# A change to a kernel

A Trainium2 kernel in Tile for eight cores. Each change is traced through the code before it is run; then its result is given, and at the end why.

## The inputs

From the reference program:

~~~python
D_MODEL = 1024
BATCH = 1
SEQ = 1024
DEPTH = 1
N_MIXERS = 3
RMS_EPS = 1e-6
BLOCK = 128
NEG = -1e30
SWA_HEAD_DIM = 64
SWA_HEADS = D_MODEL // SWA_HEAD_DIM
SWA_KV_HEADS = SWA_HEADS // 8
SWA_GROUP = SWA_HEADS // SWA_KV_HEADS
WINDOW = 128
SB_HEAD_DIM = 64
SB_HEADS = D_MODEL // SB_HEAD_DIM
RET_QK_DIM = 256
RET_HEADS = D_MODEL // RET_QK_DIM
RET_V_DIM = 2 * RET_QK_DIM
D_FF = 4 * D_MODEL
N_A = len(range(0, DEPTH, N_MIXERS))
N_B = len(range(1, DEPTH, N_MIXERS))
N_C = len(range(2, DEPTH, N_MIXERS))
kernel_name = "hybrid_swa_stickbreak_retnet_trunk"
_drawn_inputs = setup_float32
def setup_float32(seed: int = 0) -> dict:
    key = jax.random.key(0)
    ks = jax.random.split(key, 16)
    def dense(k, shape):
        return jax.random.normal(k, shape, jnp.float32) * (shape[-2] ** -0.5)
    def gain(k, shape):
        return 1.0 + 0.02 * jax.random.normal(k, shape, jnp.float32)
    swa_qkv_dim = (SWA_HEADS + 2 * SWA_KV_HEADS) * SWA_HEAD_DIM
    ret_in_dim = 2 * RET_HEADS * RET_QK_DIM + 2 * RET_HEADS * RET_V_DIM
    return {
        "x": jax.random.normal(ks[0], (BATCH, SEQ, D_MODEL), jnp.float32),
        "attn_norm": gain(ks[1], (DEPTH, D_MODEL)),
        "mlp_norm": gain(ks[2], (DEPTH, D_MODEL)),
        "final_norm": gain(ks[3], (D_MODEL,)),
        "swa_w_qkv": dense(ks[4], (N_A, D_MODEL, swa_qkv_dim)),
        "swa_sinks": 0.5 * jax.random.normal(ks[5], (N_A, SWA_HEADS), jnp.float32),
        "swa_w_o": dense(ks[6], (N_A, SWA_HEADS * SWA_HEAD_DIM, D_MODEL)),
        "sb_w_qkv": dense(ks[7], (N_B, D_MODEL, 3 * SB_HEADS * SB_HEAD_DIM)),
        "sb_w_o": dense(ks[8], (N_B, SB_HEADS * SB_HEAD_DIM, D_MODEL)),
        "ret_w_in": dense(ks[9], (N_C, D_MODEL, ret_in_dim)),
        "ret_w_o": dense(ks[10], (N_C, RET_HEADS * RET_V_DIM, D_MODEL)),
        "mlp_w_up": dense(ks[11], (DEPTH, D_MODEL, D_FF)),
        "mlp_w_down": dense(ks[12], (DEPTH, D_FF, D_MODEL)),
    }
def setup_float32(seed=0):
    import zlib
    import numpy as np
    out = dict(_drawn_inputs(seed))
    spreads = {}
    factors = {'attn_norm': 5.903, 'mlp_norm': 8.462, 'final_norm': 26.979, 'swa_sinks': 82.082}
    for name, (base, spread) in spreads.items():
        noise = np.random.default_rng([zlib.crc32(name.encode()), seed]).standard_normal(out[name].shape)
        drawn = base * np.exp(spread * noise) if base else spread * noise
        out[name] = __import__('jax').numpy.asarray(drawn.astype(out[name].dtype))
    for name, factor in factors.items():
        out[name] = (out[name] * factor).astype(out[name].dtype)
    return out
def setup_inputs():
    return {k: jnp.asarray(v).astype(jnp.bfloat16) for k, v in setup_float32(0).items()}
~~~

## The kernel

This version passes the check below.

~~~python
import numpy as np
import concourse.bass as bass
import concourse.tile as tile
from concourse import mybir
from concourse.masks import make_identity
F32 = mybir.dt.float32
BF = mybir.dt.bfloat16
HF = mybir.dt.float16
ACT = mybir.ActivationFunctionType
ALU = mybir.AluOpType
BIG = 1e30
EPS = 1e-6
def input_shard_spec():
    return {}
def kernel(tc, ins, outs):
    nc = tc.nc
    x, out = ins["x"], outs[0]
    pid = nc.sync.partition_id()
    pid_a = nc.scalar.partition_id()
    tbl = np.zeros((8, 128, 1), np.float32)
    tbl[0] = -BIG
    flag_d = nc.inline_tensor(tbl.reshape(8 * 128, 1), name="first_block_flag")
    with (
        tc.tile_pool(name="w", bufs=1) as wp,
        tc.tile_pool(name="sb", bufs=1) as sb,
        tc.tile_pool(name="wk", bufs=3) as wk,
        tc.tile_pool(name="ps", bufs=2, space=bass.MemoryType.PSUM) as ps,
    ):
        xo = sb.tile([128, 1024], BF, name="xo")
        xp = sb.tile([128, 1024], BF, name="xp")
        nc.sync.dma_start(out=xo[:], in_=x[0, bass.ds(pid * 128, 128), :])
        nc.scalar.dma_start(out=xp[:], in_=x[0, bass.ds(((pid_a + 7) % 8) * 128, 128), :])
        flag = sb.tile([128, 1], F32, name="flag")
        nc.scalar.dma_start(out=flag[:], in_=flag_d[bass.ds(pid_a * 128, 128), :])
        gA = sb.tile([128, 8], BF, name="gA")
        gM = sb.tile([128, 8], BF, name="gM")
        nc.scalar.dma_start(out=gA[:], in_=ins["attn_norm"][0, :].rearrange("(k p) -> p k", p=128))
        nc.scalar.dma_start(out=gM[:], in_=ins["mlp_norm"][0, :].rearrange("(k p) -> p k", p=128))
        gF = sb.tile([128, 1024], BF, name="gF")
        nc.scalar.dma_start(out=gF[:], in_=ins["final_norm"][:].rearrange("(o d) -> o d", o=1).to_broadcast([128, 1024]))
        snk = sb.tile([128, 16], BF, name="snk")
        nc.scalar.dma_start(out=snk[:], in_=ins["swa_sinks"][0:1, :].to_broadcast([128, 16]))
        wqkv = wp.tile([128, 8, 1280], BF, name="wqkv")
        wq_d = ins["swa_w_qkv"][0].rearrange("(k p) n -> p k n", p=128)
        nc.sync.dma_start(out=wqkv[:, :, 1024:1280], in_=wq_d[:, :, 1024:1280])
        for j in range(4):
            nc.sync.dma_start(out=wqkv[:, :, 256 * j:256 * j + 256], in_=wq_d[:, :, 256 * j:256 * j + 256])
        wo = wp.tile([128, 8, 1024], BF, name="wo")
        nc.sync.dma_start(out=wo[:], in_=ins["swa_w_o"][0].rearrange("(k p) n -> p k n", p=128))
        wup_d = ins["mlp_w_up"][0].rearrange("(k p) n -> p k n", p=128)
        wdn_d = ins["mlp_w_down"][0].rearrange("(k p) n -> p k n", p=128)
        ident = sb.tile([128, 128], BF, name="ident")
        make_identity(nc, ident[:])
        idh = sb.tile([128, 128], HF, name="idh")
        nc.vector.tensor_copy(out=idh[:], in_=ident[:])
        dist = sb.tile([128, 256], F32, name="dist")
        nc.gpsimd.iota(dist[:], pattern=[[-1, 256]], base=128, channel_multiplier=1, allow_small_or_imprecise_dtypes=True)
        nc.gpsimd.affine_select(out=dist[:], in_=dist[:], pattern=[[-1, 256]], base=128, channel_multiplier=1, compare_op=ALU.is_ge, fill=BIG * 1e4)
        nc.gpsimd.affine_select(out=dist[:], in_=dist[:], pattern=[[1, 256]], base=-1, channel_multiplier=-1, compare_op=ALU.is_ge, fill=BIG * 1e4)
        nb = sb.tile([128, 16, 256], F32, name="nb")
        for h in range(16):
            s = float(2.0 ** (-8.0 * (h + 1) / 16))
            nc.vector.tensor_scalar(out=nb[:, h, 0:128], in0=dist[:, 0:128], scalar1=-s, scalar2=flag[:, 0:1], op0=ALU.mult, op1=ALU.add)
            nc.vector.tensor_scalar(out=nb[:, h, 128:256], in0=dist[:, 128:256], scalar1=-s, scalar2=None, op0=ALU.mult)
        nsnk = sb.tile([128, 16], F32, name="nsnk")
        nc.vector.tensor_scalar(out=nsnk[:], in0=snk[:], scalar1=-1.0, scalar2=None, op0=ALU.mult)
        gAf = sb.tile([128, 8], F32, name="gAf")
        nc.vector.tensor_copy(out=gAf[:], in_=gA[:])
        gMf = sb.tile([128, 8], F32, name="gMf")
        nc.vector.tensor_copy(out=gMf[:], in_=gM[:])
        mh = sb.tile([128, 1], F32, name="mh")
        nc.vector.memset(mh[:], -0.5)
        def rstd(ss, name):
            v = sb.tile([128, 1], F32, name=name + "v")
            nc.vector.tensor_scalar(out=v[:], in0=ss, scalar1=1.0 / 1024, scalar2=EPS, op0=ALU.mult, op1=ALU.add)
            r = sb.tile([128, 1], F32, name=name + "r")
            nc.gpsimd.tensor_tensor(out=r[:], in0=v[:], in1=mh[:], op=ALU.pow)
            return r
        xT = sb.tile([128, 8, 256], HF, name="xT")
        for b, xt in ((1, xo), (0, xp)):
            junk = wk.tile([128, 1024], BF, name="junk")
            ss = sb.tile([128, 1], F32, name=f"ss{b}")
            nc.scalar.activation(out=junk[:], in_=xt[:], func=ACT.Square, accum_out=ss[:])
            r = rstd(ss[:], f"x{b}")
            u = wk.tile([128, 1024], HF, name="u")
            nc.vector.tensor_scalar(out=u[:], in0=xt[:], scalar1=r[:, 0:1], scalar2=None, op0=ALU.mult)
            pt = ps.tile([128, 8, 128], HF, name="tp")
            for k in range(8):
                nc.tensor.transpose(pt[:, k, :], u[:, 128 * k:128 * k + 128], idh[:])
            nc.vector.tensor_tensor(out=xT[:, :, 128 * b:128 * b + 128], in0=pt[:], in1=gAf[:].rearrange("p (k o) -> p k o", o=1).to_broadcast([128, 8, 128]), op=ALU.mult)
        kT = sb.tile([128, 2, 2, 256], HF, name="kT")
        nc.gpsimd.memset(kT[:], 0.0)
        pk = ps.tile([128, 256], F32, name="mm")
        for k in range(8):
            nc.tensor.matmul(pk[:], lhsT=wqkv[:, k, 1024:1152], rhs=xT[:, k, :], start=(k == 0), stop=(k == 7))
        for kv in range(2):
            for par in range(2):
                nc.scalar.copy(out=kT[64 * par:64 * par + 64, kv, par, :], in_=pk[64 * kv:64 * kv + 64, :])
        vv = sb.tile([128, 2, 128], HF, name="vv")
        pv = ps.tile([128, 2, 128], F32, name="mm")
        for b in range(2):
            for k in range(8):
                nc.tensor.matmul(pv[:, b, :], lhsT=xT[:, k, 128 * b:128 * b + 128], rhs=wqkv[:, k, 1152:1280], start=(k == 0), stop=(k == 7))
        nc.vector.tensor_copy(out=vv[:], in_=pv[:])
        qT = sb.tile([128, 8, 128], HF, name="qT")
        nmx = sb.tile([128, 16], F32, name="nmx")
        lsum = sb.tile([128, 16], F32, name="lsum")
        es = sb.tile([128, 16], F32, name="es")
        rl = sb.tile([128, 16], F32, name="rl")
        o = sb.tile([128, 16, 64], HF, name="o")
        for g in range(4):
            pq = ps.tile([128, 2, 128], F32, name="mm")
            for j in range(2):
                c = 2 * g + j
                for k in range(8):
                    nc.tensor.matmul(pq[:, j, :], lhsT=wqkv[:, k, 128 * c:128 * c + 128], rhs=xT[:, k, 128:256], start=(k == 0), stop=(k == 7))
            nc.scalar.mul(out=qT[:, 2 * g:2 * g + 2, :], in_=pq[:], mul=0.125)
            kv = g // 2
            P = wk.tile([128, 4, 256], HF, name="P")
            for j in range(2):
                c = 2 * g + j
                pS = ps.tile([128, 2, 256], F32, name="S")
                nc.tensor.matmul(pS[:].rearrange("p a b -> p (a b)"), lhsT=qT[:, c, :], rhs=kT[:, kv].rearrange("p a b -> p (a b)"), start=True, stop=True)
                for par in range(2):
                    h = 2 * c + par
                    lg = wk.tile([128, 256], F32, name="lg")
                    nc.vector.tensor_tensor_reduce(out=lg[:], in0=nb[:, h, :], in1=pS[:, par, :], scale=-1.0, scalar=nsnk[:, h:h + 1], op0=ALU.add, op1=ALU.min, accum_out=nmx[:, h:h + 1])
                    nc.scalar.activation(out=P[:, 2 * j + par, :], in_=lg[:], func=ACT.Exp, scale=-1.0, bias=nmx[:, h:h + 1], accum_out=lsum[:, h:h + 1])
            hs = slice(4 * g, 4 * g + 4)
            dsk = wk.tile([128, 4], F32, name="dsk")
            nc.vector.tensor_tensor(out=dsk[:], in0=nmx[:, hs], in1=nsnk[:, hs], op=ALU.subtract)
            nc.scalar.activation(out=es[:, hs], in_=dsk[:], func=ACT.Exp)
            nc.vector.tensor_tensor(out=es[:, hs], in0=es[:, hs], in1=lsum[:, hs], op=ALU.add)
            nc.vector.reciprocal(out=rl[:, hs], in_=es[:, hs])
            pT = ps.tile([128, 4, 2, 128], HF, name="tp")
            for i in range(4):
                for b in range(2):
                    nc.tensor.transpose(pT[:, i, b, :], P[:, i, 128 * b:128 * b + 128], idh[:])
            PT = wk.tile([128, 4, 2, 128], HF, name="PT")
            if g % 2:
                nc.scalar.copy(out=PT[:], in_=pT[:])
            else:
                nc.vector.tensor_copy(out=PT[:], in_=pT[:])
            pO = ps.tile([128, 4, 64], F32, name="mm")
            for i in range(4):
                for b in range(2):
                    nc.tensor.matmul(pO[:, i, :], lhsT=PT[:, i, b, :], rhs=vv[:, b, 64 * kv:64 * kv + 64], start=(b == 0), stop=(b == 1))
            nc.vector.tensor_tensor(out=o[:, hs, :], in0=pO[:], in1=rl[:, hs].rearrange("p (k o) -> p k o", o=1).to_broadcast([128, 4, 64]), op=ALU.mult)
        of = o[:].rearrange("p h d -> p (h d)")
        pt = ps.tile([128, 8, 128], HF, name="tp")
        for k in range(8):
            nc.tensor.transpose(pt[:, k, :], of[:, 128 * k:128 * k + 128], idh[:])
        oT = sb.tile([128, 8, 128], HF, name="oT")
        nc.vector.tensor_copy(out=oT[:], in_=pt[:])
        h = sb.tile([128, 1024], F32, name="h")
        hb = sb.tile([128, 1024], BF, name="hb")
        for n in range(2):
            pw = ps.tile([128, 512], F32, name="S")
            for k in range(8):
                nc.tensor.matmul(pw[:], lhsT=oT[:, k, :], rhs=wo[:, k, 512 * n:512 * n + 512], start=(k == 0), stop=(k == 7))
            nc.vector.tensor_tensor(out=h[:, 512 * n:512 * n + 512], in0=pw[:], in1=xo[:, 512 * n:512 * n + 512], op=ALU.add)
            nc.scalar.copy(out=hb[:, 512 * n:512 * n + 512], in_=h[:, 512 * n:512 * n + 512])
        junk = wk.tile([128, 1024], BF, name="junk")
        ssh = sb.tile([128, 1], F32, name="ssh")
        nc.scalar.activation(out=junk[:], in_=h[:], func=ACT.Square, accum_out=ssh[:])
        rh = rstd(ssh[:], "h")
        rh2 = sb.tile([128, 1], F32, name="rh2")
        nc.vector.tensor_tensor(out=rh2[:], in0=rh[:], in1=rh[:], op=ALU.mult)
        pt = ps.tile([128, 8, 128], BF, name="tp")
        for k in range(8):
            nc.tensor.transpose(pt[:, k, :], hb[:, 128 * k:128 * k + 128], ident[:])
        hT = sb.tile([128, 8, 128], BF, name="hT")
        nc.vector.tensor_tensor(out=hT[:], in0=pt[:], in1=gMf[:].rearrange("p (k o) -> p k o", o=1).to_broadcast([128, 8, 128]), op=ALU.mult)
        aT = sb.tile([128, 32, 128], BF, name="aT")
        for fc in range(8):
            wu = wk.tile([128, 8, 512], BF, name="wu")
            nc.sync.dma_start(out=wu[:], in_=wup_d[:, :, 512 * fc:512 * fc + 512])
            pu = ps.tile([128, 4, 128], F32, name="mm")
            for f in range(4):
                for k in range(8):
                    nc.tensor.matmul(pu[:, f, :], lhsT=wu[:, k, 128 * f:128 * f + 128], rhs=hT[:, k, :], start=(k == 0), stop=(k == 7))
            a1 = wk.tile([128, 4, 128], BF, name="a1")
            nc.scalar.activation(out=a1[:], in_=pu[:], func=ACT.Relu)
            nc.vector.tensor_tensor(out=aT[:, 4 * fc:4 * fc + 4, :], in0=a1[:], in1=a1[:], op=ALU.mult)
        pd = [ps.tile([128, 512], F32, name="S") for _ in range(2)]
        for fc in range(8):
            wd = wk.tile([128, 4, 1024], BF, name="wd")
            nc.sync.dma_start(out=wd[:], in_=wdn_d[:, 4 * fc:4 * fc + 4, :])
            for f in range(4):
                for n in range(2):
                    kk = 4 * fc + f
                    nc.tensor.matmul(pd[n][:], lhsT=aT[:, kk, :], rhs=wd[:, f, 512 * n:512 * n + 512], start=(kk == 0), stop=(kk == 31))
        y = sb.tile([128, 1024], F32, name="y")
        ssy = sb.tile([128, 2], F32, name="ssy")
        for n in range(2):
            nc.vector.scalar_tensor_tensor(out=y[:, 512 * n:512 * n + 512], in0=pd[n][:], scalar=rh2[:, 0:1], in1=h[:, 512 * n:512 * n + 512], op0=ALU.mult, op1=ALU.add)
            junk = wk.tile([128, 1024], BF, name="junk")
            nc.scalar.activation(out=junk[:, 0:512], in_=y[:, 512 * n:512 * n + 512], func=ACT.Square, accum_out=ssy[:, n:n + 1])
        sst = sb.tile([128, 1], F32, name="sst")
        nc.vector.tensor_tensor(out=sst[:], in0=ssy[:, 0:1], in1=ssy[:, 1:2], op=ALU.add)
        ry = rstd(sst[:], "y")
        mine = sb.tile([128, 1024], BF, name="mine")
        nc.vector.scalar_tensor_tensor(out=mine[:], in0=y[:], scalar=ry[:, 0:1], in1=gF[:], op0=ALU.mult, op1=ALU.mult)
        every = sb.tile([128, 8, 1024], BF, name="every")
        with tc.collective(replica_groups=[list(range(8))], shared_outs=[every[:]], sems=1) as cc:
            (recv,) = cc.sems
            cc.remote_dma_broadcast_einops(every[:], mine[:], remote_sem=recv, repeat="R p f -> S p R f")
            cc.wait_inc(recv, 16, acquire=[every[:]])
        nc.sync.dma_start(out=out[0].rearrange("(r p) f -> p r f", p=128), in_=every[:])
~~~

## The check

Each version is built for the chip and then run in the instruction-level simulator with its race detector on. The run must end, and the outputs must be finite and agree with the reference within bounds. A version can fail by a data race, a semaphore race, a deadlock, NaN or inf, wrong values, a read of memory that it has not written, or a refusal by the build. The simulator fills memory that was never written with NaN and refuses most reads of bytes that still belong to an earlier tile. Tile gives a tile its slot at its first write; tiles of one tag take their slots in the order in which the code first writes them, while other ready work may be reordered; a deadlock over slots is found when the kernel is built. The race detector takes semaphore waits and drains, with what follows from them, as order. Queue order serves between TensorE's matmuls and transposes, except in the row-tile case below; on another engine it does not order a compute instruction's write after an earlier compute instruction's read, whatever the distance. It also counts as data races, when nothing orders them, two engines on one PSUM bank and 32-partition quadrant, reads included; two matmuls from different row tiles of one tiling mode into one bank and quadrant; and two Pool instructions in which different Q7 cores both read or both write the same 16 partitions, the cores being counted from each operand's start partition. A wait on an engine's compute instruction covers its earlier compute instructions. Most reads of SBUF or PSUM bytes last written under another tensor's name are refused, padding included.

## Change 1, to the kernel above

~~~diff
--- before.py
+++ after.py
@@ -2,20 +2,36 @@
 import concourse.bass as bass
 import concourse.tile as tile
 from concourse import mybir
+from concourse.libnrt import PhysicalAddress, get_dma_mask_from_physical, logical_to_physical_core_id
 from concourse.masks import make_identity
 F32 = mybir.dt.float32
 BF = mybir.dt.bfloat16
 HF = mybir.dt.float16
 ACT = mybir.ActivationFunctionType
 ALU = mybir.AluOpType
+ENG = mybir.EngineType
 BIG = 1e30
 EPS = 1e-6
 def input_shard_spec():
-    return {}
+    quad = ("core_b", "hbm")
+    return {
+        "x": (None, ("core_a", "core_b", "hbm"), None),
+        "mlp_w_up": (None, None, quad),
+        "mlp_w_down": (None, None, quad),
+        "final_norm": (quad,),
+    }
+def _target(arm, rank):
+    lg = arm.logical - arm.logical % 8 + rank
+    phys = logical_to_physical_core_id(lg, arm.node_id_4, trn_type="TRN2")
+    pa = PhysicalAddress.from_phys(phys)
+    return pa.rid, pa.pnc, get_dma_mask_from_physical(arm.pa.phys, phys)
+def _pick(mask, n, skip=0):
+    e = [i for i in range(16) if mask >> i & 1][skip:skip + n]
+    assert len(e) == n
+    return sum(1 << i for i in e)
 def kernel(tc, ins, outs):
     nc = tc.nc
     x, out = ins["x"], outs[0]
-    pid = nc.sync.partition_id()
     pid_a = nc.scalar.partition_id()
     tbl = np.zeros((8, 128, 1), np.float32)
     tbl[0] = -BIG
@@ -23,187 +39,239 @@
     with (
         tc.tile_pool(name="w", bufs=1) as wp,
         tc.tile_pool(name="sb", bufs=1) as sb,
-        tc.tile_pool(name="wk", bufs=3) as wk,
+        tc.tile_pool(name="wk", bufs=2) as wk,
         tc.tile_pool(name="ps", bufs=2, space=bass.MemoryType.PSUM) as ps,
     ):
-        xo = sb.tile([128, 1024], BF, name="xo")
-        xp = sb.tile([128, 1024], BF, name="xp")
-        nc.sync.dma_start(out=xo[:], in_=x[0, bass.ds(pid * 128, 128), :])
-        nc.scalar.dma_start(out=xp[:], in_=x[0, bass.ds(((pid_a + 7) % 8) * 128, 128), :])
-        flag = sb.tile([128, 1], F32, name="flag")
-        nc.scalar.dma_start(out=flag[:], in_=flag_d[bass.ds(pid_a * 128, 128), :])
-        gA = sb.tile([128, 8], BF, name="gA")
-        gM = sb.tile([128, 8], BF, name="gM")
-        nc.scalar.dma_start(out=gA[:], in_=ins["attn_norm"][0, :].rearrange("(k p) -> p k", p=128))
-        nc.scalar.dma_start(out=gM[:], in_=ins["mlp_norm"][0, :].rearrange("(k p) -> p k", p=128))
-        gF = sb.tile([128, 1024], BF, name="gF")
-        nc.scalar.dma_start(out=gF[:], in_=ins["final_norm"][:].rearrange("(o d) -> o d", o=1).to_broadcast([128, 1024]))
-        snk = sb.tile([128, 16], BF, name="snk")
-        nc.scalar.dma_start(out=snk[:], in_=ins["swa_sinks"][0:1, :].to_broadcast([128, 16]))
-        wqkv = wp.tile([128, 8, 1280], BF, name="wqkv")
-        wq_d = ins["swa_w_qkv"][0].rearrange("(k p) n -> p k n", p=128)
-        nc.sync.dma_start(out=wqkv[:, :, 1024:1280], in_=wq_d[:, :, 1024:1280])
-        for j in range(4):
-            nc.sync.dma_start(out=wqkv[:, :, 256 * j:256 * j + 256], in_=wq_d[:, :, 256 * j:256 * j + 256])
-        wo = wp.tile([128, 8, 1024], BF, name="wo")
-        nc.sync.dma_start(out=wo[:], in_=ins["swa_w_o"][0].rearrange("(k p) n -> p k n", p=128))
-        wup_d = ins["mlp_w_up"][0].rearrange("(k p) n -> p k n", p=128)
-        wdn_d = ins["mlp_w_down"][0].rearrange("(k p) n -> p k n", p=128)
-        ident = sb.tile([128, 128], BF, name="ident")
-        make_identity(nc, ident[:])
-        idh = sb.tile([128, 128], HF, name="idh")
-        nc.vector.tensor_copy(out=idh[:], in_=ident[:])
-        dist = sb.tile([128, 256], F32, name="dist")
-        nc.gpsimd.iota(dist[:], pattern=[[-1, 256]], base=128, channel_multiplier=1, allow_small_or_imprecise_dtypes=True)
-        nc.gpsimd.affine_select(out=dist[:], in_=dist[:], pattern=[[-1, 256]], base=128, channel_multiplier=1, compare_op=ALU.is_ge, fill=BIG * 1e4)
-        nc.gpsimd.affine_select(out=dist[:], in_=dist[:], pattern=[[1, 256]], base=-1, channel_multiplier=-1, compare_op=ALU.is_ge, fill=BIG * 1e4)
-        nb = sb.tile([128, 16, 256], F32, name="nb")
-        for h in range(16):
-            s = float(2.0 ** (-8.0 * (h + 1) / 16))
-            nc.vector.tensor_scalar(out=nb[:, h, 0:128], in0=dist[:, 0:128], scalar1=-s, scalar2=flag[:, 0:1], op0=ALU.mult, op1=ALU.add)
-            nc.vector.tensor_scalar(out=nb[:, h, 128:256], in0=dist[:, 128:256], scalar1=-s, scalar2=None, op0=ALU.mult)
-        nsnk = sb.tile([128, 16], F32, name="nsnk")
-        nc.vector.tensor_scalar(out=nsnk[:], in0=snk[:], scalar1=-1.0, scalar2=None, op0=ALU.mult)
-        gAf = sb.tile([128, 8], F32, name="gAf")
-        nc.vector.tensor_copy(out=gAf[:], in_=gA[:])
-        gMf = sb.tile([128, 8], F32, name="gMf")
-        nc.vector.tensor_copy(out=gMf[:], in_=gM[:])
-        mh = sb.tile([128, 1], F32, name="mh")
-        nc.vector.memset(mh[:], -0.5)
-        def rstd(ss, name):
-            v = sb.tile([128, 1], F32, name=name + "v")
-            nc.vector.tensor_scalar(out=v[:], in0=ss, scalar1=1.0 / 1024, scalar2=EPS, op0=ALU.mult, op1=ALU.add)
-            r = sb.tile([128, 1], F32, name=name + "r")
-            nc.gpsimd.tensor_tensor(out=r[:], in0=v[:], in1=mh[:], op=ALU.pow)
-            return r
-        xT = sb.tile([128, 8, 256], HF, name="xT")
-        for b, xt in ((1, xo), (0, xp)):
-            junk = wk.tile([128, 1024], BF, name="junk")
-            ss = sb.tile([128, 1], F32, name=f"ss{b}")
-            nc.scalar.activation(out=junk[:], in_=xt[:], func=ACT.Square, accum_out=ss[:])
-            r = rstd(ss[:], f"x{b}")
-            u = wk.tile([128, 1024], HF, name="u")
-            nc.vector.tensor_scalar(out=u[:], in0=xt[:], scalar1=r[:, 0:1], scalar2=None, op0=ALU.mult)
+        kvs = sb.tile([128, 2, 128], HF, name="kvs")
+        kvp = sb.tile([128, 2, 128], HF, name="kvp")
+        hTo = sb.tile([128, 8, 128], BF, name="hTo")
+        hTr = [sb.tile([128, 8, 128], BF, name=f"hT{j}") for j in range(1, 4)]
+        hx = sb.tile([128, 4, 258], BF, name="hx")
+        hr = sb.tile([128, 4, 258], BF, name="hr")
+        aS = sb.tile([128, 4, 2, 4, 128], BF, name="aS")
+        aA = [sb.tile([128, 4, 2, 4, 128], BF, name=f"aA{t}") for t in range(4)]
+        ys = [sb.tile([128, 258], BF, name=f"ys{t}") for t in range(4)]
+        yb = [sb.tile([128, 2, 4, 258], BF, name=f"yb{t}") for t in range(4)]
+        with tc.collective(
+            replica_groups=[list(range(8))],
+            shared_outs=[kvp[:], *[t[:] for t in hTr], hr[:], *[t[:] for t in aA], *[t[:] for t in yb]],
+            sems=13,
+        ) as cc:
+            s_kv, s_h, s_hr, s_a, s_y = cc.sems[0], cc.sems[1:4], cc.sems[4], cc.sems[5:9], cc.sems[9:13]
+            def arms():
+                for arm in tc.SwitchCoreId([ENG.Pool], n=256):
+                    yield arm, arm.logical % 8
+            def send(arm, src, dsts, mask):
+                return bass.RemoteDMATransfer(
+                    dma_engine_mask=mask,
+                    srcs=[bass.Src(src)],
+                    dsts=[bass.Dst(ap, rid=_target(arm, r)[0], pnc=_target(arm, r)[1], write_sem=s.sem) for r, ap, s in dsts],
+                    alu_op=bass.HOSTGEN_ALU_COPY,
+                )
+            xo = sb.tile([128, 1024], BF, name="xo")
+            nc.sync.dma_start(out=xo[:], in_=x[0])
+            wqkv = wp.tile([128, 8, 1280], BF, name="wqkv")
+            wq_d = ins["swa_w_qkv"][0].rearrange("(k p) n -> p k n", p=128)
+            nc.sync.dma_start(out=wqkv[:, :, 1024:1280], in_=wq_d[:, :, 1024:1280])
+            for j in range(4):
+                nc.sync.dma_start(out=wqkv[:, :, 256 * j:256 * j + 256], in_=wq_d[:, :, 256 * j:256 * j + 256])
+            wo = wp.tile([128, 8, 1024], BF, name="wo")
+            wo_d = ins["swa_w_o"][0].rearrange("(k p) n -> p k n", p=128)
+            for j in range(2):
+                nc.sync.dma_start(out=wo[:, :, 512 * j:512 * j + 512], in_=wo_d[:, :, 512 * j:512 * j + 512])
+            wup = wp.tile([128, 8, 1024], BF, name="wup")
+            wup_d = ins["mlp_w_up"][0].rearrange("(k p) n -> p k n", p=128)
+            for j in range(2):
+                nc.sync.dma_start(out=wup[:, :, 512 * j:512 * j + 512], in_=wup_d[:, :, 512 * j:512 * j + 512])
+            wdn = wp.tile([128, 32, 256], BF, name="wdn")
+            wdn_d = ins["mlp_w_down"][0].rearrange("(k p) n -> p k n", p=128)
+            for j in range(4):
+                nc.sync.dma_start(out=wdn[:, 8 * j:8 * j + 8, :], in_=wdn_d[:, 8 * j:8 * j + 8, :])
+            gA = sb.tile([128, 8], BF, name="gA")
+            gM = sb.tile([128, 8], BF, name="gM")
+            nc.scalar.dma_start(out=gA[:], in_=ins["attn_norm"][0, :].rearrange("(k p) -> p k", p=128))
+            flag = sb.tile([128, 1], F32, name="flag")
+            nc.scalar.dma_start(out=flag[:], in_=flag_d[bass.ds(pid_a * 128, 128), :])
+            snk = sb.tile([128, 16], BF, name="snk")
+            nc.scalar.dma_start(out=snk[:], in_=ins["swa_sinks"][0:1, :].to_broadcast([128, 16]))
+            nc.scalar.dma_start(out=gM[:], in_=ins["mlp_norm"][0, :].rearrange("(k p) -> p k", p=128))
+            gF = sb.tile([128, 256], BF, name="gF")
+            nc.scalar.dma_start(out=gF[:], in_=ins["final_norm"][:].rearrange("(o d) -> o d", o=1).to_broadcast([128, 256]))
+            ident = sb.tile([128, 128], BF, name="ident")
+            make_identity(nc, ident[:])
+            idh = sb.tile([128, 128], HF, name="idh")
+            nc.vector.tensor_copy(out=idh[:], in_=ident[:])
+            dist = sb.tile([128, 256], F32, name="dist")
+            nc.gpsimd.iota(dist[:], pattern=[[-1, 256]], base=128, channel_multiplier=1, allow_small_or_imprecise_dtypes=True)
+            nc.gpsimd.affine_select(out=dist[:], in_=dist[:], pattern=[[-1, 256]], base=128, channel_multiplier=1, compare_op=ALU.is_ge, fill=BIG * 1e4)
+            nc.gpsimd.affine_select(out=dist[:], in_=dist[:], pattern=[[1, 256]], base=-1, channel_multiplier=-1, compare_op=ALU.is_ge, fill=BIG * 1e4)
+            mh = sb.tile([128, 2], F32, name="mh")
+            nc.vector.memset(mh[:], -0.5)
+            for t in yb:
+                nc.gpsimd.memset(t[:].rearrange("p a b c -> p (a b c)").bitcast(F32), 1.0)
+            def rstd(ss, n, name):
+                v = sb.tile([128, n], F32, name=name + "v")
+                nc.vector.tensor_scalar(out=v[:], in0=ss, scalar1=1.0 / 1024, scalar2=EPS, op0=ALU.mult, op1=ALU.add)
+                r = sb.tile([128, n], F32, name=name + "r")
+                nc.gpsimd.tensor_tensor(out=r[:], in0=v[:], in1=mh[:, 0:n], op=ALU.pow)
+                return r
+            gAf = sb.tile([128, 8], F32, name="gAf")
+            nc.vector.tensor_copy(out=gAf[:], in_=gA[:])
+            gMf = sb.tile([128, 8], F32, name="gMf")
+            nc.vector.tensor_copy(out=gMf[:], in_=gM[:])
+            xT = sb.tile([128, 8, 128], HF, name="xT")
+            junk = wk.tile([128, 1024], BF, name="junk", bufs=1)
+            ssx = sb.tile([128, 1], F32, name="ssx")
+            nc.scalar.activation(out=junk[:], in_=xo[:], func=ACT.Square, accum_out=ssx[:])
+            rx = rstd(ssx[:], 1, "x")
+            u = wk.tile([128, 1024], HF, name="u", bufs=1)
+            nc.vector.tensor_scalar(out=u[:], in0=xo[:], scalar1=rx[:, 0:1], scalar2=None, op0=ALU.mult)
             pt = ps.tile([128, 8, 128], HF, name="tp")
             for k in range(8):
                 nc.tensor.transpose(pt[:, k, :], u[:, 128 * k:128 * k + 128], idh[:])
-            nc.vector.tensor_tensor(out=xT[:, :, 128 * b:128 * b + 128], in0=pt[:], in1=gAf[:].rearrange("p (k o) -> p k o", o=1).to_broadcast([128, 8, 128]), op=ALU.mult)
-        kT = sb.tile([128, 2, 2, 256], HF, name="kT")
-        nc.gpsimd.memset(kT[:], 0.0)
-        pk = ps.tile([128, 256], F32, name="mm")
-        for k in range(8):
-            nc.tensor.matmul(pk[:], lhsT=wqkv[:, k, 1024:1152], rhs=xT[:, k, :], start=(k == 0), stop=(k == 7))
-        for kv in range(2):
-            for par in range(2):
-                nc.scalar.copy(out=kT[64 * par:64 * par + 64, kv, par, :], in_=pk[64 * kv:64 * kv + 64, :])
-        vv = sb.tile([128, 2, 128], HF, name="vv")
-        pv = ps.tile([128, 2, 128], F32, name="mm")
-        for b in range(2):
-            for k in range(8):
-                nc.tensor.matmul(pv[:, b, :], lhsT=xT[:, k, 128 * b:128 * b + 128], rhs=wqkv[:, k, 1152:1280], start=(k == 0), stop=(k == 7))
-        nc.vector.tensor_copy(out=vv[:], in_=pv[:])
-        qT = sb.tile([128, 8, 128], HF, name="qT")
-        nmx = sb.tile([128, 16], F32, name="nmx")
-        lsum = sb.tile([128, 16], F32, name="lsum")
-        es = sb.tile([128, 16], F32, name="es")
-        rl = sb.tile([128, 16], F32, name="rl")
-        o = sb.tile([128, 16, 64], HF, name="o")
-        for g in range(4):
-            pq = ps.tile([128, 2, 128], F32, name="mm")
-            for j in range(2):
-                c = 2 * g + j
+            nc.vector.tensor_tensor(out=xT[:], in0=pt[:], in1=gAf[:].rearrange("p (k o) -> p k o", o=1).to_broadcast([128, 8, 128]), op=ALU.mult)
+            pk = ps.tile([128, 2, 128], F32, name="mm")
+            for k in range(8):
+                nc.tensor.matmul(pk[:, 0, :], lhsT=wqkv[:, k, 1024:1152], rhs=xT[:, k, :], start=(k == 0), stop=(k == 7))
+            for k in range(8):
+                nc.tensor.matmul(pk[:, 1, :], lhsT=xT[:, k, :], rhs=wqkv[:, k, 1152:1280], start=(k == 0), stop=(k == 7))
+            nc.vector.tensor_copy(out=kvs[:], in_=pk[:])
+            for arm, r in arms():
+                nxt = (r + 1) % 8
+                cc.remote_dma_fused([send(arm, kvs[:], [(nxt, kvp[:], s_kv)], _pick(_target(arm, nxt)[2], 8))])
+            cc.wait_inc(s_kv, 8, acquire=[kvp[:]])
+            nb = sb.tile([128, 16, 256], F32, name="nb")
+            for h in range(16):
+                s = float(2.0 ** (-8.0 * (h + 1) / 16))
+                nc.vector.tensor_scalar(out=nb[:, h, 0:128], in0=dist[:, 0:128], scalar1=-s, scalar2=flag[:, 0:1], op0=ALU.mult, op1=ALU.add)
+                nc.vector.tensor_scalar(out=nb[:, h, 128:256], in0=dist[:, 128:256], scalar1=-s, scalar2=None, op0=ALU.mult)
+            nsnk = sb.tile([128, 16], F32, name="nsnk")
+            nc.vector.tensor_scalar(out=nsnk[:], in0=snk[:], scalar1=-1.0, scalar2=None, op0=ALU.mult)
+            kT = sb.tile([128, 2, 2, 256], HF, name="kT")
+            nc.gpsimd.memset(kT[:], 0.0)
+            for b, src in ((1, kvs), (0, kvp)):
+                for kv in range(2):
+                    for par in range(2):
+                        nc.scalar.copy(out=kT[64 * par:64 * par + 64, kv, par, 128 * b:128 * b + 128], in_=src[64 * kv:64 * kv + 64, 0, :])
+            qT = sb.tile([128, 8, 128], HF, name="qT")
+            nmx = sb.tile([128, 16], F32, name="nmx")
+            lsum = sb.tile([128, 16], F32, name="lsum")
+            es = sb.tile([128, 16], F32, name="es")
+            rl = sb.tile([128, 16], F32, name="rl")
+            o = sb.tile([128, 16, 64], HF, name="o")
+            for g in range(4):
+                pq = ps.tile([128, 2, 128], F32, name="mm")
+                for j in range(2):
+                    c = 2 * g + j
+                    for k in range(8):
+                        nc.tensor.matmul(pq[:, j, :], lhsT=wqkv[:, k, 128 * c:128 * c + 128], rhs=xT[:, k, :], start=(k == 0), stop=(k == 7))
+                nc.scalar.mul(out=qT[:, 2 * g:2 * g + 2, :], in_=pq[:], mul=0.125)
+            for g in range(4):
+                kv = g // 2
+                P = wk.tile([128, 4, 256], HF, name="P")
+                for j in range(2):
+                    c = 2 * g + j
+                    pS = ps.tile([128, 2, 256], F32, name="S")
+                    nc.tensor.matmul(pS[:].rearrange("p a b -> p (a b)"), lhsT=qT[:, c, :], rhs=kT[:, kv].rearrange("p a b -> p (a b)"), start=True, stop=True)
+                    for par in range(2):
+                        h = 2 * c + par
+                        lg = wk.tile([128, 256], F32, name="lg")
+                        nc.vector.tensor_tensor_reduce(out=lg[:], in0=nb[:, h, :], in1=pS[:, par, :], scale=-1.0, scalar=nsnk[:, h:h + 1], op0=ALU.add, op1=ALU.min, accum_out=nmx[:, h:h + 1])
+                        nc.scalar.activation(out=P[:, 2 * j + par, :], in_=lg[:], func=ACT.Exp, scale=-1.0, bias=nmx[:, h:h + 1], accum_out=lsum[:, h:h + 1])
+                hs = slice(4 * g, 4 * g + 4)
+                dsk = wk.tile([128, 4], F32, name="dsk")
+                nc.vector.tensor_tensor(out=dsk[:], in0=nmx[:, hs], in1=nsnk[:, hs], op=ALU.subtract)
+                nc.scalar.activation(out=es[:, hs], in_=dsk[:], func=ACT.Exp)
+                nc.vector.tensor_tensor(out=es[:, hs], in0=es[:, hs], in1=lsum[:, hs], op=ALU.add)
+                nc.vector.reciprocal(out=rl[:, hs], in_=es[:, hs])
+                pT = ps.tile([128, 4, 2, 128], HF, name="tp")
+                for i in range(4):
+                    for b in range(2):
+                        nc.tensor.transpose(pT[:, i, b, :], P[:, i, 128 * b:128 * b + 128], idh[:])
+                PT = wk.tile([128, 4, 2, 128], HF, name="PT")
+                if g % 2:
+                    nc.scalar.copy(out=PT[:], in_=pT[:])
+                else:
+                    nc.vector.tensor_copy(out=PT[:], in_=pT[:])
+                pO = ps.tile([128, 4, 64], F32, name="mm")
+                for i in range(4):
+                    for b, src in ((1, kvs), (0, kvp)):
+                        nc.tensor.matmul(pO[:, i, :], lhsT=PT[:, i, b, :], rhs=src[:, 1, 64 * kv:64 * kv + 64], start=(b == 1), stop=(b == 0))
+                nc.vector.tensor_tensor(out=o[:, hs, :], in0=pO[:], in1=rl[:, hs].rearrange("p (k o) -> p k o", o=1).to_broadcast([128, 4, 64]), op=ALU.mult)
+            of = o[:].rearrange("p h d -> p (h d)")
+            pt = ps.tile([128, 8, 128], HF, name="tp")
+            for k in range(8):
+                nc.tensor.transpose(pt[:, k, :], of[:, 128 * k:128 * k + 128], idh[:])
+            oT = sb.tile([128, 8, 128], HF, name="oT")
+            nc.vector.tensor_copy(out=oT[:], in_=pt[:])
+            ssh = sb.tile([128, 4], F32, name="ssh")
+            for n in range(2):
+                pw = ps.tile([128, 2, 256], F32, name="S")
                 for k in range(8):
-                    nc.tensor.matmul(pq[:, j, :], lhsT=wqkv[:, k, 128 * c:128 * c + 128], rhs=xT[:, k, 128:256], start=(k == 0), stop=(k == 7))
-            nc.scalar.mul(out=qT[:, 2 * g:2 * g + 2, :], in_=pq[:], mul=0.125)
-            kv = g // 2
-            P = wk.tile([128, 4, 256], HF, name="P")
-            for j in range(2):
-                c = 2 * g + j
-                pS = ps.tile([128, 2, 256], F32, name="S")
-                nc.tensor.matmul(pS[:].rearrange("p a b -> p (a b)"), lhsT=qT[:, c, :], rhs=kT[:, kv].rearrange("p a b -> p (a b)"), start=True, stop=True)
-                for par in range(2):
-                    h = 2 * c + par
-                    lg = wk.tile([128, 256], F32, name="lg")
-                    nc.vector.tensor_tensor_reduce(out=lg[:], in0=nb[:, h, :], in1=pS[:, par, :], scale=-1.0, scalar=nsnk[:, h:h + 1], op0=ALU.add, op1=ALU.min, accum_out=nmx[:, h:h + 1])
-                    nc.scalar.activation(out=P[:, 2 * j + par, :], in_=lg[:], func=ACT.Exp, scale=-1.0, bias=nmx[:, h:h + 1], accum_out=lsum[:, h:h + 1])
-            hs = slice(4 * g, 4 * g + 4)
-            dsk = wk.tile([128, 4], F32, name="dsk")
-            nc.vector.tensor_tensor(out=dsk[:], in0=nmx[:, hs], in1=nsnk[:, hs], op=ALU.subtract)
-            nc.scalar.activation(out=es[:, hs], in_=dsk[:], func=ACT.Exp)
-            nc.vector.tensor_tensor(out=es[:, hs], in0=es[:, hs], in1=lsum[:, hs], op=ALU.add)
-            nc.vector.reciprocal(out=rl[:, hs], in_=es[:, hs])
-            pT = ps.tile([128, 4, 2, 128], HF, name="tp")
-            for i in range(4):
-                for b in range(2):
-                    nc.tensor.transpose(pT[:, i, b, :], P[:, i, 128 * b:128 * b + 128], idh[:])
-            PT = wk.tile([128, 4, 2, 128], HF, name="PT")
-            if g % 2:
-                nc.scalar.copy(out=PT[:], in_=pT[:])
-            else:
-                nc.vector.tensor_copy(out=PT[:], in_=pT[:])
-            pO = ps.tile([128, 4, 64], F32, name="mm")
-            for i in range(4):
-                for b in range(2):
-                    nc.tensor.matmul(pO[:, i, :], lhsT=PT[:, i, b, :], rhs=vv[:, b, 64 * kv:64 * kv + 64], start=(b == 0), stop=(b == 1))
-            nc.vector.tensor_tensor(out=o[:, hs, :], in0=pO[:], in1=rl[:, hs].rearrange("p (k o) -> p k o", o=1).to_broadcast([128, 4, 64]), op=ALU.mult)
-        of = o[:].rearrange("p h d -> p (h d)")
-        pt = ps.tile([128, 8, 128], HF, name="tp")
-        for k in range(8):
-            nc.tensor.transpose(pt[:, k, :], of[:, 128 * k:128 * k + 128], idh[:])
-        oT = sb.tile([128, 8, 128], HF, name="oT")
-        nc.vector.tensor_copy(out=oT[:], in_=pt[:])
-        h = sb.tile([128, 1024], F32, name="h")
-        hb = sb.tile([128, 1024], BF, name="hb")
-        for n in range(2):
-            pw = ps.tile([128, 512], F32, name="S")
-            for k in range(8):
-                nc.tensor.matmul(pw[:], lhsT=oT[:, k, :], rhs=wo[:, k, 512 * n:512 * n + 512], start=(k == 0), stop=(k == 7))
-            nc.vector.tensor_tensor(out=h[:, 512 * n:512 * n + 512], in0=pw[:], in1=xo[:, 512 * n:512 * n + 512], op=ALU.add)
-            nc.scalar.copy(out=hb[:, 512 * n:512 * n + 512], in_=h[:, 512 * n:512 * n + 512])
-        junk = wk.tile([128, 1024], BF, name="junk")
-        ssh = sb.tile([128, 1], F32, name="ssh")
-        nc.scalar.activation(out=junk[:], in_=h[:], func=ACT.Square, accum_out=ssh[:])
-        rh = rstd(ssh[:], "h")
-        rh2 = sb.tile([128, 1], F32, name="rh2")
-        nc.vector.tensor_tensor(out=rh2[:], in0=rh[:], in1=rh[:], op=ALU.mult)
-        pt = ps.tile([128, 8, 128], BF, name="tp")
-        for k in range(8):
-            nc.tensor.transpose(pt[:, k, :], hb[:, 128 * k:128 * k + 128], ident[:])
-        hT = sb.tile([128, 8, 128], BF, name="hT")
-        nc.vector.tensor_tensor(out=hT[:], in0=pt[:], in1=gMf[:].rearrange("p (k o) -> p k o", o=1).to_broadcast([128, 8, 128]), op=ALU.mult)
-        aT = sb.tile([128, 32, 128], BF, name="aT")
-        for fc in range(8):
-            wu = wk.tile([128, 8, 512], BF, name="wu")
-            nc.sync.dma_start(out=wu[:], in_=wup_d[:, :, 512 * fc:512 * fc + 512])
-            pu = ps.tile([128, 4, 128], F32, name="mm")
-            for f in range(4):
-                for k in range(8):
-                    nc.tensor.matmul(pu[:, f, :], lhsT=wu[:, k, 128 * f:128 * f + 128], rhs=hT[:, k, :], start=(k == 0), stop=(k == 7))
-            a1 = wk.tile([128, 4, 128], BF, name="a1")
-            nc.scalar.activation(out=a1[:], in_=pu[:], func=ACT.Relu)
-            nc.vector.tensor_tensor(out=aT[:, 4 * fc:4 * fc + 4, :], in0=a1[:], in1=a1[:], op=ALU.mult)
-        pd = [ps.tile([128, 512], F32, name="S") for _ in range(2)]
-        for fc in range(8):
-            wd = wk.tile([128, 4, 1024], BF, name="wd")
-            nc.sync.dma_start(out=wd[:], in_=wdn_d[:, 4 * fc:4 * fc + 4, :])
-            for f in range(4):
-                for n in range(2):
-                    kk = 4 * fc + f
-                    nc.tensor.matmul(pd[n][:], lhsT=aT[:, kk, :], rhs=wd[:, f, 512 * n:512 * n + 512], start=(kk == 0), stop=(kk == 31))
-        y = sb.tile([128, 1024], F32, name="y")
-        ssy = sb.tile([128, 2], F32, name="ssy")
-        for n in range(2):
-            nc.vector.scalar_tensor_tensor(out=y[:, 512 * n:512 * n + 512], in0=pd[n][:], scalar=rh2[:, 0:1], in1=h[:, 512 * n:512 * n + 512], op0=ALU.mult, op1=ALU.add)
-            junk = wk.tile([128, 1024], BF, name="junk")
-            nc.scalar.activation(out=junk[:, 0:512], in_=y[:, 512 * n:512 * n + 512], func=ACT.Square, accum_out=ssy[:, n:n + 1])
-        sst = sb.tile([128, 1], F32, name="sst")
-        nc.vector.tensor_tensor(out=sst[:], in0=ssy[:, 0:1], in1=ssy[:, 1:2], op=ALU.add)
-        ry = rstd(sst[:], "y")
-        mine = sb.tile([128, 1024], BF, name="mine")
-        nc.vector.scalar_tensor_tensor(out=mine[:], in0=y[:], scalar=ry[:, 0:1], in1=gF[:], op0=ALU.mult, op1=ALU.mult)
-        every = sb.tile([128, 8, 1024], BF, name="every")
-        with tc.collective(replica_groups=[list(range(8))], shared_outs=[every[:]], sems=1) as cc:
-            (recv,) = cc.sems
-            cc.remote_dma_broadcast_einops(every[:], mine[:], remote_sem=recv, repeat="R p f -> S p R f")
-            cc.wait_inc(recv, 16, acquire=[every[:]])
-        nc.sync.dma_start(out=out[0].rearrange("(r p) f -> p r f", p=128), in_=every[:])
+                    nc.tensor.matmul(pw[:].rearrange("p a b -> p (a b)"), lhsT=oT[:, k, :], rhs=wo[:, k, 512 * n:512 * n + 512], start=(k == 0), stop=(k == 7))
+                nc.vector.tensor_tensor(out=hx[:, 2 * n:2 * n + 2, 0:256], in0=pw[:], in1=xo[:, 512 * n:512 * n + 512].rearrange("p (a b) -> p a b", a=2), op=ALU.add)
+            pt = ps.tile([128, 8, 128], BF, name="tp")
+            for k in range(8):
+                nc.tensor.transpose(pt[:, k, :], hx[:, k // 2, 128 * (k % 2):128 * (k % 2) + 128], ident[:])
+            nc.vector.tensor_tensor(out=hTo[:], in0=pt[:], in1=gMf[:].rearrange("p (k o) -> p k o", o=1).to_broadcast([128, 8, 128]), op=ALU.mult)
+            for arm, r in arms():
+                q0, me = r - r % 4, r % 4
+                dsts = []
+                for g in range(4):
+                    if g != me:
+                        j = [i for i in range(4) if i != g].index(me)
+                        dsts.append((q0 + g, hTr[j][:], s_h[j]))
+                cc.remote_dma_fused([send(arm, hTo[:], dsts, 0xFFFF)])
+            for j in range(3):
+                cc.wait_inc(s_h[j], 16, acquire=[hTr[j][:]])
+            junk = wk.tile([128, 4, 256], BF, name="junk", bufs=1)
+            nc.scalar.activation(out=junk[:], in_=hx[:, :, 0:256], func=ACT.Square, accum_out=ssh[:, 0:1])
+            nc.vector.tensor_scalar(out=ssh[:, 1:2], in0=ssh[:, 0:1], scalar1=1.0 / 1024, scalar2=EPS, op0=ALU.mult, op1=ALU.add)
+            nc.vector.reciprocal(out=ssh[:, 2:3], in_=ssh[:, 1:2])
+            for g in range(4):
+                nc.vector.tensor_copy(out=hx[:, g, 256:258].bitcast(F32), in_=ssh[:, 2:3])
+            for arm, r in arms():
+                q0, me = r - r % 4, r % 4
+                cc.remote_dma_fused([send(arm, hx[:, g, :], [(q0 + g, hr[:, me, :], s_hr)], 0xF << (4 * g)) for g in range(4)])
+            cc.wait_inc(s_hr, 16, acquire=[hr[:]])
+            with tc.manual_schedule(engines={ENG.PE}):
+                for j in range(4):
+                    src = hTo if j == 0 else hTr[j - 1]
+                    for hf in range(2):
+                        pu = ps.tile([128, 4, 128], F32, name="mm")
+                        for f in range(4):
+                            for k in range(8):
+                                nc.tensor.matmul(pu[:, f, :], lhsT=wup[:, k, 512 * hf + 128 * f:512 * hf + 128 * f + 128], rhs=src[:, k, :], start=(k == 0), stop=(k == 7))
+                        a1 = wk.tile([128, 4, 128], BF, name="a1")
+                        nc.scalar.activation(out=a1[:], in_=pu[:], func=ACT.Relu)
+                        nc.vector.tensor_tensor(out=aS[:, j, hf], in0=a1[:], in1=a1[:], op=ALU.mult)
+                        for arm, r in arms():
+                            q0, me = r - r % 4, r % 4
+                            t = me if j == 0 else [i for i in range(4) if i != me][j - 1]
+                            cc.remote_dma_fused([send(arm, aS[:, j, hf], [(q0 + g, aA[t][:, me, hf], s_a[t]) for g in range(4)], 0xFFFF)])
+                for t in range(4):
+                    cc.wait_inc(s_a[t], 128, acquire=[aA[t][:]])
+                for t in range(4):
+                    pd = ps.tile([128, 256], F32, name="S")
+                    for kk in range(32):
+                        nc.tensor.matmul(pd[:], lhsT=aA[t][:, kk // 8, kk // 4 % 2, kk % 4, :], rhs=wdn[:, kk, :], start=(kk == 0), stop=(kk == 31))
+                    y = wk.tile([128, 256], F32, name="y")
+                    nc.vector.scalar_tensor_tensor(out=y[:], in0=pd[:], scalar=hr[:, t, 256:258].bitcast(F32), in1=hr[:, t, 0:256], op0=ALU.mult, op1=ALU.add)
+                    jk = wk.tile([128, 256], BF, name="jk")
+                    nc.scalar.activation(out=jk[:], in_=y[:], func=ACT.Square, accum_out=ys[t][:, 256:258].bitcast(F32))
+                    nc.vector.tensor_tensor(out=ys[t][:, 0:256], in0=y[:], in1=gF[:], op=ALU.mult)
+                    for arm, r in arms():
+                        m = _target(arm, 0)[2]
+                        cc.remote_dma_fused([send(arm, ys[t][:], [(0, yb[t][:, r // 4, r % 4, :], s_y[t])], _pick(m, 8))])
+                        if r == 0:
+                            cc.wait_inc(s_y[t], 64, acquire=[yb[t][:]])
+                    st = wk.tile([128, 2], F32, name="st")
+                    nc.vector.tensor_reduce(out=st[:], in_=yb[t][:, :, :, 256:258].bitcast(F32).rearrange("p a b o -> p a (b o)"), axis=mybir.AxisListType.X, op=ALU.add)
+                    ry = rstd(st[:], 2, f"y{t}")
+                    for g in range(2):
+                        ob = wk.tile([128, 4, 256], BF, name="ob")
+                        if g:
+                            nc.scalar.mul(out=ob[:], in_=yb[t][:, g, :, 0:256], mul=ry[:, g:g + 1])
+                        else:
+                            nc.vector.tensor_scalar(out=ob[:], in0=yb[t][:, g, :, 0:256], scalar1=ry[:, g:g + 1], scalar2=None, op0=ALU.mult)
+                        nc.sync.dma_start(out=out[0, 512 * g + 128 * t:512 * g + 128 * t + 128, :], in_=ob[:].rearrange("p a b -> p (a b)"))
~~~

### Trace

1. The diff, in order.
 - Imports, `ENG`, `_target`, `_pick`: remote routes and engine masks.
 - `input_shard_spec`: x split over eight ranks; `mlp_w_up` and `mlp_w_down` columns and `final_norm` split over four.
 - `wk` drops to two buffers.
 - New tiles kvs, kvp, hTo, hTr, hx, hr, aS, aA, ys, yb; one collective opens with 13 semaphores and kvp, hTr, hr, aA, yb as `shared_outs`.
 - Loads: resident wup and wdn; x without a dynamic offset.
 - `mh` grows to two columns; new Pool memset of each `yb`.
 - K and V are computed for one block and sent to the next rank.
 - Attention reads kvs and kvp; h is kept as bf16 in hx.
 - h exchange, hx exchange, up-projection and aS exchange, down-projection, ys to rank 0, final scaling, output.

2. Space. Weights: 20480 + 3 × 16384 = 69632 bytes per partition. sb: the exchange tiles take 73024 with padding (aA 32768, yb 16512, aS 8192), the rest about 31800 (nb 16384). wk: about 23700. The total is near 198100 against about 212,800, so it fits. PSUM tags tp, mm, S have two banks each, six of eight.

3. K and V. `pk[:, 0, :]` finishes its eight matmuls before `pk[:, 1, :]` starts, so the second start clears only bits nobody needs again. kvs holds K transposed in row 0 and V in row 1. kT takes b=1 from kvs and b=0 from kvp, and `pO` starts at b=1 and stops at b=0. Does rank 0 misuse rank 7's block? `flag` adds -1e30 to columns 0:128 there, so those weights become 0. It closes.

4. Semaphore counts.
 - s_kv: one sender, eight engines, wait 8.
 - s_h[j]: one sender each, 16 engines, wait 16. Receiver 2 hears from 0, 1, 3 as j = 0, 1, 2; its t for j=1..3 is 0, 1, 3, matching.
 - s_hr: four senders, four engines each (`0xF << (4 * g)`), wait 16.
 - s_a[t]: four senders, two halves, 16 engines: 128, the wait.
 - s_y[t]: eight senders with eight engines: 64, waited for only on rank 0.
 Each wait is the whole total, so no partial set can satisfy it.

5. Indices. Sender `me` produces hidden chunk 8·me + 4·hf + f; the reader uses `kk // 8, kk // 4 % 2, kk % 4`. At kk=0 this is (0,0,0), at 13 it is (1,1,1), at 31 it is (3,1,3); wdn row chunk kk agrees. `hr[:, me, :]` receives column quarter g of block me, and `yb[t][:, r // 4, r % 4, :]` gives rows 512g + 128t. Output columns are four quarters of 256. All match.

6. Arithmetic. The reciprocal of ss/1024 + eps equals the former rh squared. It is put bitwise in hx columns 256:258; a row is 516 bytes, so the fp32 word lies at 516t + 512, a multiple of four. ys carries its sum of squares the same way, and `tensor_reduce` adds four quarters in fp32. h rounded to bf16 is a small loss beside bf16 outputs.

7. Operand legality. The yb memset covers 2064 bf16 = 1032 fp32 words and targets SBUF, legal for Pool. `scalar_tensor_tensor` has one PSUM input. The ACT copies into kT start at partitions 0 or 64. Nothing here is refused.

8. Deadlock? On every rank the kv, h and hx sends precede their waits in program order, and all eight aS sends precede the s_a waits. Rank 0's s_y wait needs ys from the others, which need only rank 0's earlier sends. PE under `manual_schedule` finishes all up matmuls before the down ones. No cycle appears.

9. Unwritten reads. Ranks 1 to 7 receive no ys, yet read yb. `nc.gpsimd.memset(t[:]...bitcast(F32), 1.0)` writes it in full there, so their outputs are finite. `ssh` column 3 is never read; hx 256:258 is written before the hx send.

10. The same memset on rank 0. yb is in `shared_outs`, given over at the `with tc.collective(` line, and the memset comes after that. On rank 0 it is a local write to bytes that ranks 0 to 7 write remotely. Does anything order rank 4's write of `yb[0][:, 1, 0, :]` after it? Rank 4 sends ys[0] after s_a, s_hr and s_h, whose increments come from ranks 4 to 7, and after s_kv, from rank 3. Rank 3's kvs send comes before its own kvp wait, and its data come from local inputs alone. Ranks 5 to 7 take kv from 4 to 6.

11. So no semaphore of this program leads from rank 0 to ranks 4 to 7; the only link between them in the other direction is rank 7 to rank 0 for kvp. Ranks 1 to 3 do depend on rank 0's h and aS, but that does not reach ranks 4 to 7. What remains is a ready signal of the collective. If rank 0 gives it at the opening, it precedes the memset; if it is given at the first send, it may follow. The line that would place it is not printed. `wait_inc(..., acquire=[yb...])` returns yb to rank 0 only afterwards, which fits a hand-over at the opening.

12. Would it show in values? The memset runs early and ys late, so the numbers would probably be right; the detector judges order, not distance. Other remote targets, kvp, hTr, hr and aA, have no local write, so step 10 is confined to yb. aS, hx and ys are not rewritten after their sends.

13. Weighing. Counts, indices, space and arithmetic close. The one opening is the local memset of `yb` after the collective has published it, with no printed path from rank 0 to the second quad's senders. The forecast is a data race on yb at rank 0, with real doubt because the moment of the ready signal is not printed; should that signal follow the memset, the version would pass.

Verdict before the run: it fails with a data race (chance of passing: 46 in 100).

### Result

The version produced NaN or inf.

~~~text
concourse.bass_interp.WorkerFailure: Worker process crashed during simulation: 4 (exit code 1), 6 (exit code 1), 7 (exit code 1)
Worker 4 raised bass_rust.NonfiniteError: hx_114 has 1 nan elements, 0.0030281007751937986%
(The other workers' errors are in this exception's `raised`, and on stderr.)
~~~

## Trying a fix

Workers 4, 6 and 7 stop on `hx`; the count and percentage are worker 4's. One NaN at 0.003028% means 33024 elements, 128 × 258: exactly one source `hx[:, g, :]` of the hx exchange, read as bf16. Columns 256:258 hold the fp32 reciprocal from `ssh[:, 2:3]`, put there through `bitcast(F32)`. Its low 16 mantissa bits are arbitrary, and seen as bf16 they are inf or NaN for 256 of 65536 patterns, so the fp32 number is sound while half of it is not. The added send that reads the row as bf16 set this off. The send has to read the words as fp32: that exponent lies in the upper half, which is a finite bf16 value or the reciprocal's own top half. Recasting source and destination keeps every byte. `ys[t]` carries its fp32 sum the same way, so its send is mended too.

~~~diff
--- before.py
+++ after.py
@@ -233,5 +233,5 @@
             for arm, r in arms():
                 q0, me = r - r % 4, r % 4
-                cc.remote_dma_fused([send(arm, hx[:, g, :], [(q0 + g, hr[:, me, :], s_hr)], 0xF << (4 * g)) for g in range(4)])
+                cc.remote_dma_fused([send(arm, hx[:, g, :].bitcast(F32), [(q0 + g, hr[:, me, :].bitcast(F32), s_hr)], 0xF << (4 * g)) for g in range(4)])
             cc.wait_inc(s_hr, 16, acquire=[hr[:]])
             with tc.manual_schedule(engines={ENG.PE}):
@@ -263,5 +263,5 @@
                     for arm, r in arms():
                         m = _target(arm, 0)[2]
-                        cc.remote_dma_fused([send(arm, ys[t][:], [(0, yb[t][:, r // 4, r % 4, :], s_y[t])], _pick(m, 8))])
+                        cc.remote_dma_fused([send(arm, ys[t][:].bitcast(F32), [(0, yb[t][:, r // 4, r % 4, :].bitcast(F32), s_y[t])], _pick(m, 8))])
                         if r == 0:
                             cc.wait_inc(s_y[t], 64, acquire=[yb[t][:]])
~~~

Each row becomes 129 fp32 words, starts at a multiple of four bytes and stays finite in that view. Bytes, engine masks, semaphore totals and space do not change, and all local reads keep their present dtypes. Two risks remain: the remote send may not take a recast operand, and the local memset of `yb`, which the stop at `hx` may have hidden, may now show as a data race. The odds lean towards passing. Chance of passing: 66 in 100.

The patched version failed with a data race.

~~~text
concourse.bass_interp.WorkerRaceCondition: Worker process crashed during simulation: 1 (exit code 1)
Worker 1 raised bass_rust.RaceCondition: Multi-core race on yb0_125: prior op issued by core 0, current op issued by core 5 (detected on core 0)
WRITE(yb0_125) without proper synchronization with prior op WRITE(yb0_125) which is core 0 Pool instruction #10, but this WRITE is only synchronized with core 0 Pool instructions through #4.
Prior Instruction I-178 :  PL Memset wait:S[DMAHOSTGEN0_88]>=16 out=[dt.float32@yb0_125_set:[[1032, 128], [1, 1032]]] mode=Const constant=1065353216  update:S[Pool_88]++1 layer=timed_kernel
[cut]
~~~

### A second try, on top of the first

The first cause held: no NaN is reported now, and the second fault, which it hid, shows. The race is on `yb0_125`: core 5's remote write, detected on core 0, is unordered against core 0's Pool instruction #10. The printed prior instruction is that memset: 1032 fp32 words of 1065353216, which is 1.0. Core 5 is ordered only after core 0's Pool instructions through #4, likely those behind the ready signal given when the collective opened. Steps 10 and 11 foresaw this: `yb` is handed over in `shared_outs`, the added memset follows inside, and no later increment leads from core 0 to cores 4 to 7. The write has to precede the hand-over, so all four memsets go between the allocation and `with tc.collective(`; the ready signal can then cover them. No other receive tile is written locally.

~~~diff
--- before.py
+++ after.py
@@ -53,4 +53,6 @@
         ys = [sb.tile([128, 258], BF, name=f"ys{t}") for t in range(4)]
         yb = [sb.tile([128, 2, 4, 258], BF, name=f"yb{t}") for t in range(4)]
+        for t in yb:
+            nc.gpsimd.memset(t[:].rearrange("p a b c -> p (a b c)").bitcast(F32), 1.0)
         with tc.collective(
             replica_groups=[list(range(8))],
@@ -108,6 +110,4 @@
             mh = sb.tile([128, 2], F32, name="mh")
             nc.vector.memset(mh[:], -0.5)
-            for t in yb:
-                nc.gpsimd.memset(t[:].rearrange("p a b c -> p (a b c)").bitcast(F32), 1.0)
             def rstd(ss, n, name):
                 v = sb.tile([128, n], F32, name=name + "v")
~~~

The four memsets become earlier writes of tiles that the opening gives over, so the ready signal should wait for them and every sender for that signal. Cores 1 to 7 still read written, finite bytes. Space and counts stay. The risks are a ready signal that does not wait for an earlier Pool write, and a further race or a value error that the stop on `yb0_125` hid. Passing is the likelier end. Chance of passing: 80 in 100.

The patched version passed the check.

The pass, which was not run on a chip, confirms the patches of both tries together. The first message names `hx` for worker 4 alone; that workers 6 and 7 stopped on `hx` too is inferred, since their errors are not printed. The second run reached core 5's write of `yb0_125` with no NaN reported. Moving the memsets cures the race: the opening can now wait for them. "likely those behind the ready signal" guesses at lines not printed. The first try's recast only quiets the check, since the bytes stay the same; its `ys` half was not run alone.

## Why change 1 failed

Two rules decide the case. The first is a finiteness scan in the operand's dtype, which comes from the first message. In the kernel before the change every fp32 statistic stayed in an `F32` tile of its own core, and only `mine`, true bf16 values, was sent. `ys` packs a second scalar in the same way, and no run tested that send as bf16.

On a chip the copy moves bytes and the receiver bitcasts them back, so only the checker objects.

The second rule comes from the race message: a peer's write into a shared tile has to be ordered after the owner's earlier local writes to the same bytes. Unless a later increment leads from owner to sender, only the hand-over at the opening can carry that order, so a local write after the opening is not covered. Before the change `every` had no local write at all, so its opening had none to cover.

The trace in hindsight. Step 6 missed the first fault. It noted that the reciprocal "is put bitwise in hx columns 256:258", checked only the alignment, and did not ask how the send reads those columns. With 8 × 128 = 1024 scalars at 1 in 256, about four bad patterns were to be expected. Step 9 asked only whether those columns had been written, not what they hold when read as bf16. Step 13 is therefore wrong to call the memset of `yb` the one opening; the first run stopped on the other.

Step 8 treats the announced waits as points that hold a rank in program order. `cc.wait_inc` by default executes nothing; later accesses of the acquired buffers wait.

The suspicion of steps 10 to 13 was a real fault, hidden by the first stop: the second run reported it, and the patched version, with the memsets before the opening, passed. Step 12's guess that the values would probably be right was tested by no run. Step 11 is wrong to call kvp the only link from ranks 4 to 7 to rank 0: their `ys` sends raise `s_y` there, as step 4 counts. That does not touch its point that no increment after the memset leads from rank 0 to them.

To carry over. When a change packs an fp32 value into a bf16 tile through a bitcast and sends the tile as bf16, check whether the low half can form a NaN or inf pattern under a finiteness scan by dtype, and count how many values are packed. Put every local write that prepares a shared receive tile before the collective opens, unless a later increment leads from its owner to each sender.
